# A change to a kernel

A Trainium2 kernel in Tile for eight cores. Each change is traced through the code before it is run; then its result is given, and at the end why.

## The inputs

From the reference program:

~~~python
D_MODEL = 1024
BATCH = 1
SEQ = 512
DEPTH = 1
N_META = 16
RET_HEADS = 4
RET_QK_HEAD = 128
RET_V_HEAD = 256
RET_CHUNK = 128
ROPE_BASE = 10000.0
HY_WIDTH = D_MODEL
HY_SHORT_CONV = 3
HY_EMB_DIM = 33
HY_FILTER_ORDER = 64
HY_FAST_DECAY_PCT = 0.3
HY_SLOW_DECAY_PCT = 1.5
HY_DECAY_TARGET = 1e-2
N_EXPERTS = 16
EC_CAPACITY = 2
D_FF_EXPERT = 2 * D_MODEL
RMS_EPS = 1e-6
RET_QK_W = RET_HEADS * RET_QK_HEAD
RET_V_W = RET_HEADS * RET_V_HEAD
IN_SPLITS = (RET_QK_W, RET_QK_W, RET_V_W, RET_V_W, 3 * HY_WIDTH, D_MODEL, D_MODEL)
IN_PROJ_W = sum(IN_SPLITS)
kernel_name = 'hybrid_retention_hyena_ecmoe_encoder'
~~~

The reference program's inputs, by name, type and shape, before any split over the cores:

~~~text
x: bfloat16 [1, 512, 1024]
meta_tokens: bfloat16 [16, 1024]
norm1_g: bfloat16 [1, 1024]
w_in: bfloat16 [1, 1024, 8192]
ret_decay_fwd: bfloat16 [1, 4]
ret_decay_bwd: bfloat16 [1, 4]
ret_head_norm_g: bfloat16 [1, 1024]
w_ret_out: bfloat16 [1, 1024, 1024]
hy_conv_w: bfloat16 [1, 3, 3072]
hy_conv_b: bfloat16 [1, 3072]
hy_filt_w1: bfloat16 [1, 33, 64]
hy_filt_b1: bfloat16 [1, 64]
hy_filt_w2: bfloat16 [1, 64, 64]
hy_filt_b2: bfloat16 [1, 64]
hy_filt_w3: bfloat16 [1, 64, 64]
hy_filt_b3: bfloat16 [1, 64]
hy_filt_freq: bfloat16 [1, 64]
hy_filt_w4: bfloat16 [1, 64, 2048]
hy_skip: bfloat16 [1, 1024]
w_hy_out: bfloat16 [1, 1024, 1024]
w_o: bfloat16 [1, 1024, 1024]
norm2_g: bfloat16 [1, 1024]
w_router: bfloat16 [1, 1024, 16]
w_exp_gate: bfloat16 [1, 16, 1024, 2048]
w_exp_up: bfloat16 [1, 16, 1024, 2048]
w_exp_down: bfloat16 [1, 16, 2048, 1024]
final_norm_g: bfloat16 [1024]
~~~

## The kernel

This version passes the check below.

~~~python
import contextlib
import math
import ml_dtypes
import numpy as np
import concourse.bass as bass
import concourse.tile as tile
from concourse import mybir
T = 528
D = 1024
NE = 16
CAP = 66
FF = 2048
NCORE = 8
EPS = 1e-6
BF = mybir.dt.bfloat16
F16 = mybir.dt.float16
F32 = mybir.dt.float32
ALU = mybir.AluOpType
ACTF = mybir.ActivationFunctionType
AX = mybir.AxisListType
C8 = ("core_a", "core_b", "hbm")
K_D = 0
K_CA = 5
K_SA = 10
K_CAN = 15
K_TOK = 20
K_INV = 25
K_MB = 30
K_MBV = 31
K_ID = 32
K_SEL = K_ID + 128
K_FE = K_SEL + 66
K_SGN = K_FE + 66
NCF = K_SGN + 1
NW1 = 5
NW2 = 9
MAGIC = 12582912.0
TWO_PI = 2.0 * math.pi
class Placed:
    def __init__(self, pool, order=(), base=0):
        self.pool, self.at, self.end = pool, {}, base
        for name, size in order:
            self.place(name, size)
    def place(self, key, size):
        self.at[key] = self.end
        self.end += (size + 31) // 32 * 32
    def tile(self, shape, dt, name, tag=None, bufs=1):
        key = tag or name
        size = int(np.prod(shape[1:])) * (4 if dt == F32 else 2)
        if key not in self.at:
            self.place(key, ((size + 31) // 32 * 32) * bufs)
        kw = dict(tag=tag) if tag else {}
        return self.pool.tile(list(shape), dt, name=name, bufs=bufs, offset=self.at[key], **kw)
def input_shard_spec():
    return {
        "w_ret_out": (None, None, C8),
        "w_hy_out": (None, None, C8),
        "w_o": (None, None, C8),
        "hy_skip": (None, C8),
        "w_router": (None, C8, None),
        "final_norm_g": (C8,),
        "w_exp_gate": (None, C8, None, None),
        "w_exp_up": (None, C8, None, None),
        "w_exp_down": (None, C8, None, None),
    }
def _tables():
    p = np.arange(128)
    t = np.arange(T, dtype=np.float64)
    tn = t / (T - 1)
    fr = np.linspace(1e-4, 15, 16)
    a2 = (2 * np.pi * t / T)[:, None] * fr[None, :]
    feat = np.concatenate([tn[:, None], np.cos(a2), -np.sin(a2)], -1).T
    cf = np.zeros((NCORE, 128, NCF), np.float32)
    for r in range(NCORE):
        for j in range(5):
            n = 128 * j + p
            th = np.pi * (2 * n + 1) / 1056
            sc = -2.0 / 1056 * (n < T)
            cf[r, :, K_CA + j] = np.cos(th / 2) * sc
            cf[r, :, K_SA + j] = np.sin(th / 2) * sc
            cf[r, :, K_CAN + j] = -np.cos(th / 2) * sc
            tok = 16 + n if j < 4 else p
            cf[r, :, K_TOK + j] = tok
            cf[r, :, K_D + j] = (r % 2) * 264.0
            if j == 4:
                cf[r, :, K_INV + j] = np.where(p < 16, 0.0, 10000.0)
        cf[r, :, K_MB] = math.log(128.0 ** -0.5)
        cf[r, :, K_MBV] = np.where(p < 16, math.log(128.0 ** -0.5), -30000.0)
        cf[r, :, K_ID:K_ID + 128] = np.eye(128)
        for i in range(50):
            cf[r, i, K_SEL + 16 + i] = 1.0
        for i in range(16):
            cf[r, (66 if r == 0 else 50) + i, K_SEL + i] = 1.0
        cf[r, :, K_SGN] = 1.0 - 2.0 * (p % 2)
        cf[r, 0:33, K_FE:K_FE + 66] = feat[:, 66 * r:66 * r + 66]
    inv = 10000.0 ** (-np.arange(64) / 64.0)
    ang = inv[:, None] * t[None, :]
    cos, sin = np.cos(ang), np.sin(ang)
    mx, mn = math.log(1e-2) / 0.3, math.log(1e-2) / 1.5
    deltas = np.abs(np.linspace(mn, mx, D))
    winp = np.zeros((640, D))
    winp[:T] = np.exp(-tn[:, None] * deltas[None, :])
    ch = np.zeros((NCORE, 128, 1056 + 640), np.float16)
    for r in range(NCORE):
        ch[r, :64, 0:T] = cos
        ch[r, 64:, 0:T] = cos
        ch[r, :64, T:2 * T] = sin
        ch[r, 64:, T:2 * T] = -sin
        ch[r, :, 1056:] = winp[:, r * 128:(r + 1) * 128].reshape(5, 128, 128).transpose(1, 0, 2).reshape(128, 640)
    k = np.arange(T)
    ph = np.pi * ((np.outer(2 * k + 1, 2 * k + 1)) % 4224) / 2112
    dft = (-np.cos(ph)).astype(np.float16)
    dft0 = np.ascontiguousarray(dft[:512].reshape(4, 128, T).transpose(1, 0, 2))
    dft1 = np.ascontiguousarray(dft[512:])
    return cf, ch, dft0, dft1
def kernel(tc: tile.TileContext, ins: dict, outs: list) -> None:
    nc = tc.nc
    G = [list(range(8))]
    pid = nc.partition_id()
    half = pid % 2
    head = pid // 2
    cf_np, ch_np, dft0_np, dft1_np = _tables()
    cf_d = nc.inline_tensor(cf_np, name="cfd")
    ch_d = nc.inline_tensor(ch_np, name="chd")
    dft0_d = nc.inline_tensor(dft0_np, name="dftd0")
    dft1_d = nc.inline_tensor(dft1_np, name="dftd1")
    V, S, P, TE = nc.vector, nc.scalar, nc.gpsimd, nc.tensor
    sync_dep = mybir.DependencyInfo(mybir.DependencyClass.Sync, mybir.DependencyReason.DATA)
    ET = mybir.EngineType
    with contextlib.ExitStack() as es:
        sb = es.enter_context(tc.sbuf_pool(name="sb", bufs=1))
        wp = es.enter_context(tc.sbuf_pool(name="wp", bufs=NW1))
        ps = es.enter_context(tc.psum_pool(name="ps", bufs=1))
        def big(name="big", bufs=3):
            return ps.tile([128, 2, 512], F32, tag="big", bufs=bufs, name=name)
        def flat(t):
            return t[:].rearrange("p a b -> p (a b)")
        def small(shape=(128, 512), dt=F32, name="small"):
            return ps.tile(list(shape), dt, tag="small", bufs=2, name=name)
        def warm(n, k=512, wmat=None):
            pw_ = small(name="warm")
            if wmat is None:
                wmat = wo[:].rearrange("p c f -> p (c f)")
            for _ in range(n):
                TE.matmul(pw_[:, 0:k], wmat[:, 0:128], wmat[:, 0:k], start=True, stop=True)
        def rsqrt(out, in_):
            S.activation(out, in_, ACTF.Ln)
            S.activation(out, out, ACTF.Exp, scale=-0.5)
        LNEXP, SILU = "natural_log_exp_and_others", "silu_and_others"
        evXF = sb.tile([128, 8, 8, 66], F16, name="evXF")
        hT = evXF[:].rearrange("p c r f -> p c (r f)")
        evFv = evXF[:].rearrange("p c r f -> p (c r f)")[:, 0:4160].rearrange("p (q r f) -> p q r f", q=4, r=8).bitcast(BF)
        evF = [evFv[:, j] for j in range(4)]
        evHD = sb.tile([64, 640], F16, name="evHD")
        evHDv = evHD[:, 0:T].rearrange("p (r f) -> p r f", r=8)
        evA = sb.tile([128, 8, 528], F16, name="evA")
        evBH = sb.tile([128, 8, 640], F16, name="evBH")
        evB = evBH[:, :, 0:528]
        evH = evBH[:].bitcast(BF)
        evH4 = sb.tile([128, 8, 128], BF, name="evH4")
        P.memset(evH4[:], 0.0)
        evM = sb.tile([128, 8, 528], F16, name="evM")
        evP = sb.tile([128, 8, 85], F32, name="evP")
        evG = sb.tile([CAP, 8, 4], F32, name="evG")
        evY0 = sb.tile([CAP, 8, 128], BF, name="evY0")
        evY1 = sb.tile([CAP, 8, 128], BF, name="evY1")
        area = es.enter_context(tc.sbuf_pool(name="area", bufs=1))
        cc = es.enter_context(tc.collective(
            replica_groups=G, sems=17,
            shared_outs=[evXF[:], evHDv, evA[:], evB[:, :, 0:272], evB[:, :, 272:T], evM[:, :, 0:272], evM[:, :, 272:T], evP[:], evH[:, :, 0:512], evH4[0:16], evG[:], evY0[:], evY1[:], *evF]))
        sems = cc.sems
        es.enter_context(tc.manual_schedule(engines={ET.PE, ET.Activation, ET.DVE, ET.Pool, ET.SP}))
        ea = Placed(area, (
            ("hx", 2048), ("xn", 2048), ("hxT", 1056), ("wu1", 2048), ("wkk", 2048), ("wq", 2048), ("wg", 4096),
            ("hTq", 4224), ("wu2", 2048), ("wv", 4096), ("ch", 3392), ("wu0", 2048), ("mk", 5280), ("xn2", 5280),
            ("v", 2560), ("PT", 2640), ("kT", 1056), ("qT", 528), ("sg", 2112), ("osq", 1056), ("rso", 1056), ("csq", 1056)))
        def allgather(ev, mine, i, pat="R p c f -> S p (R c) f"):
            cc.remote_dma_broadcast_einops(ev, mine, remote_sem=sems[i], repeat=pat)
            cc.wait_inc(sems[i], 16, acquire=[ev])
        S.preload_act_table_set(LNEXP)
        dft = ea.tile([128, 2, 5, 640], F16, name="dft")
        S.dma_start(out=dft[:, 0, 0:2, 0:T], in_=dft0_d[:, 0:2, :])
        hx = ea.tile([82, D], BF, name="hx")
        xin = ins["x"][0]
        nc.sync.dma_start(out=hx[0:50, :], in_=xin[bass.ds(pid * 66, 50), :])
        nc.sync.dma_start(out=hx[50:66, :], in_=xin[bass.ds(((pid + 6) % 7) * 66 + 50, 16), :])
        nc.sync.dma_start(out=hx[66:82, :], in_=ins["meta_tokens"][:, :])
        cf = sb.tile([128, NCF], F32, name="cf")
        nc.sync.dma_start(out=cf[:], in_=cf_d[bass.ds(pid, 1), :, :].rearrange("a p f -> (a p) f"))
        prm0 = ea.tile([32, 128], BF, name="prm0")
        V.memset(prm0[:], 0.0)
        prm = ea.tile([32, 128], BF, name="prm")
        V.memset(prm[:], 0.0)
        S.dma_start(out=prm0[0:8, :], in_=ins["norm1_g"][0].rearrange("(c p) -> c p", p=128))
        mlp = ea.tile([64, 192], BF, name="mlp")
        mlpb = ea.tile([64, 4], BF, name="mlpb")
        mk = ea.tile([128, 5, 264], F32, name="mk")
        mk2 = ea.tile([128, 5, 264], F32, name="mk2", tag="xn2")
        P.iota(mk[:, 0:4, :], pattern=[[-128, 4], [1, 264]], base=-16, channel_multiplier=-1, allow_small_or_imprecise_dtypes=True)
        P.iota(mk[:, 4, :], pattern=[[1, 264]], base=0, channel_multiplier=-1, allow_small_or_imprecise_dtypes=True)
        dec = ea.tile([128, 2], BF, name="dec")
        P.dma_start(out=dec[:, 0:1], in_=ins["ret_decay_fwd"][0:1, bass.ds(head, 1)].to_broadcast([128, 1]))
        P.dma_start(out=dec[:, 1:2], in_=ins["ret_decay_bwd"][0:1, bass.ds(head, 1)].to_broadcast([128, 1]))
        P.dma_start(out=mlp[0:33, 0:64], in_=ins["hy_filt_w1"][0])
        for i, n in ((0, "hy_filt_b1"), (3, "hy_filt_freq")):
            P.dma_start(out=mlpb[:, i:i + 1], in_=ins[n][0].rearrange("(p o) -> p o", o=1))
        win_t = ins["w_in"][0].rearrange("(c p) f -> p c f", p=128)
        hist = []
        def wdma(out, in_, depth=5):
            d = nc.sync.dma_start(out=out, in_=in_)
            if len(hist) >= depth:
                tc.add_manual_dep(d.ins, hist[-depth].ins.name, sync_dep, reason="pace")
            hist.append(d)
        def wload(name, off, n):
            t = ea.tile([128, 8, n], BF, name=name)
            wdma(t[:], win_t[:, :, off])
            return t
        wu = [None] * 3
        wu[1] = wload("wu1", bass.ds(pid * 128 + 4096, 128), 128)
        nc.sync.dma_start(out=mlp[:, 64:128], in_=ins["hy_filt_w2"][0])
        nc.sync.dma_start(out=mlp[:, 128:192], in_=ins["hy_filt_w3"][0])
        for i, n in ((1, "hy_filt_b2"), (2, "hy_filt_b3")):
            nc.sync.dma_start(out=mlpb[:, i:i + 1], in_=ins[n][0].rearrange("(p o) -> p o", o=1))
        wdma(dft[:, 0, 2:4, 0:T], dft0_d[:, 2:4, :])
        V.memset(evHD[:, T:640], 0.0)
        ones_b = sb.tile([128, 128], BF, name="ones_b")
        V.memset(ones_b[:], 1.0 / 256)
        id16 = ea.tile([128, 128], F16, name="id16")
        V.tensor_copy(id16[:], cf[:, K_ID:K_ID + 128])
        idb = ea.tile([32, 32], BF, name="idb")
        V.tensor_copy(idb[:], cf[0:32, K_ID:K_ID + 32])
        sel = ea.tile([82, 66], F16, name="sel")
        V.tensor_copy(sel[:], cf[0:82, K_SEL:K_SEL + 66])
        st = ea.tile([82, 4], F32, name="st")
        xn = ea.tile([82, D], F16, name="xn")
        S.activation(xn[:], hx[:], ACTF.Square, accum_out=st[:, 0:1])
        V.tensor_scalar(st[:, 1:2], st[:, 0:1], 1.0 / D, EPS, ALU.mult, ALU.add)
        rsqrt(st[:, 2:3], st[:, 1:2])
        pp = small([128, 1024], BF, name="pp")
        TE.transpose(pp[:, 0:32], prm0[:], idb[:])
        pf = sb.tile([128, 40], F32, name="pf")
        V.tensor_copy(pf[:, 0:8], pp[:, 0:8])
        V.tensor_scalar(xn[:], hx[:], st[:, 2:3], None, ALU.mult)
        hxT = ea.tile([128, 8, 66], F16, name="hxT")
        for hh in range(2):
            px = small(name="pxT")
            for c in range(4):
                TE.matmul(px[:, 66 * c:66 * c + 66], xn[:, 128 * (4 * hh + c):128 * (4 * hh + c) + 128], sel[:], start=True, stop=True)
            hx_op = V.tensor_tensor(hxT[:, 4 * hh:4 * hh + 4, :], px[:, 0:264].rearrange("p (c f) -> p c f", c=4),
                            pf[:, 4 * hh:4 * hh + 4].unsqueeze(2).to_broadcast([128, 4, 66]), ALU.mult)
        allgather(evXF[:], hxT[:], 0, "R p c f -> S p c R f")
        wg = wload("wg", bass.ds(head * 256 + 2048, 256), 256)
        tc.add_manual_dep(hist[-1].ins, hx_op.ins.name, sync_dep, reason="exchange first")
        nc.sync.dma_start(out=prm[8:17, :],
                          in_=ins["hy_conv_w"][0].rearrange("k (s f) -> (k s) f", s=3)[:, bass.ds(pid * 128, 128)])
        nc.sync.dma_start(out=prm[17:20, :], in_=ins["hy_conv_b"][0].rearrange("(s f) -> s f", s=3)[:, bass.ds(pid * 128, 128)])
        nc.sync.dma_start(out=prm[20:21, :], in_=ins["hy_skip"][:, :])
        nc.sync.dma_start(out=prm[21:22, :], in_=ins["norm2_g"][0:1, bass.ds(pid * 128, 128)])
        nc.sync.dma_start(out=prm[22:30, :], in_=ins["norm2_g"][0].rearrange("(c p) -> c p", p=128))
        retg = ea.tile([128, 2], BF, name="retg")
        P.dma_start(out=retg[:], in_=ins["ret_head_norm_g"][0, bass.ds(head * 256, 256)].rearrange("(p o) -> p o", o=2))
        w4 = ea.tile([64, 2, 128], BF, name="w4")
        wdma(w4[:], ins["hy_filt_w4"][0].rearrange("k (i f) -> k i f", i=2)[:, :, bass.ds(pid * 128, 128)])
        wkk = wload("wkk", bass.ds(head * 128 + 512, 128), 128)
        ch = ea.tile([128, 1696], F16, name="ch")
        wdma(ch[:], ch_d[bass.ds(pid, 1), :, :].rearrange("a p f -> (a p) f"))
        wq = wload("wq", bass.ds(head * 128, 128), 128)
        wu[2] = wload("wu2", bass.ds(pid * 128 + 5120, 128), 128)
        wv = wload("wv", bass.ds(head * 256 + 1024, 256), 256)
        wu[0] = wload("wu0", bass.ds(pid * 128 + 3072, 128), 128)
        cosk, sink, win = ch[:, 0:T], ch[:, T:2 * T], ch[:, 1056:1696]
        P.memset(dft[:, :, 0:4, T:640], 0.0)
        V.memset(dft[:, :, 4, :], 0.0)
        wdma(dft[0:16, 0, 4, 0:T], dft1_d[:, :])
        wro = sb.tile([128, 4, 2, 128], BF, name="wro")
        wdma(wro[:], ins["w_ret_out"][0].rearrange("(h p s) f -> p h s f", h=4, s=2))
        wga = wload("wga", bass.ds(pid * 128 + 6144, 128), 128)
        wgb = wload("wgb", bass.ds(pid * 128 + 7168, 128), 128)
        who = sb.tile([128, 8, 128], BF, name="who")
        wdma(who[:], ins["w_hy_out"][0].rearrange("(c p) f -> p c f", p=128))
        xo = sb.tile([128, 5, 128], BF, name="xo")
        V.memset(xo[:, 4, :], 0.0)
        wdma(xo[:, 0:4, :], xin.rearrange("(j p) f -> p j f", p=128)[:, :, bass.ds(pid * 128, 128)])
        P.dma_start(out=xo[0:16, 4, :], in_=ins["meta_tokens"][:, bass.ds(pid * 128, 128)])
        wo = sb.tile([128, 8, 128], BF, name="wo")
        wdma(wo[:], ins["w_o"][0].rearrange("(c p) f -> p c f", p=128))
        wrb = sb.tile([128, NE], BF, name="wrb")
        P.dma_start(out=wrb[:], in_=ins["w_router"][0])
        gfb = sb.tile([128, 128], BF, name="gfb")
        P.dma_start(out=gfb[:], in_=ins["final_norm_g"].rearrange("(o f) -> o f", o=1).to_broadcast([128, 128]))
        wgu = {}
        wdn = {}
        pieces = []
        for e in range(2):
            for f4 in range(4):
                pieces += [(e, f4, 0), (e, f4, 1)]
            for f4 in range(4):
                pieces.append((e, f4, 2))
        def wpiece(i, pool):
            e, f4, m = pieces[i]
            sh = [128, 8, 512] if m < 2 else [128, 4, 1024]
            t = area.tile(sh, BF, name="wa%d" % i, offset=8192 * pool) if isinstance(pool, int) else \
                pool.tile(sh, BF, tag="w", name="w")
            if m < 2:
                src = ins[("w_exp_gate", "w_exp_up")[m]][0, e].rearrange("(c p) f -> p c f", p=128)
                for hh in range(4):
                    wdma(t[:, 2 * hh:2 * hh + 2, :], src[:, 2 * hh:2 * hh + 2, 512 * f4:512 * f4 + 512], 4 if i < 12 else 6)
                wgu[e, f4, m] = t
            else:
                src = ins["w_exp_down"][0, e].rearrange("(c p) f -> p c f", p=128)
                for hh in range(4):
                    wdma(t[:, hh, :], src[:, 4 * f4 + hh, :], 4 if i < 12 else 6)
                wdn[e, f4] = t
        for i in range(NW1):
            wpiece(i, wp)
        V.tensor_scalar(mk[:], mk[:], cf[:, K_D:K_D + 1], None, ALU.add)
        lgt = ea.tile([128, 8], F32, name="lgt")
        V.tensor_copy(lgt[:, 0:2], dec[:])
        V.tensor_scalar(lgt[:, 2:4], lgt[:, 0:2], -1.0, None, ALU.mult)
        V.tensor_tensor(lgt[:, 2:4], lgt[:, 2:4], lgt[:, 0:2], ALU.min)
        S.activation(lgt[:, 4:6], lgt[:, 2:4], ACTF.Exp)
        S.activation(lgt[:, 4:6], lgt[:, 4:6], ACTF.Ln, bias=1.0)
        mlpf = ea.tile([64, 196], F32, name="mlpf")
        V.tensor_copy(mlpf[0:33, 0:64], mlp[0:33, 0:64])
        V.tensor_copy(mlpf[:, 192:196], mlpb[:])
        V.tensor_copy(mlpf[:, 64:192], mlp[:, 64:192])
        V.tensor_scalar(lgt[:, 2:4], lgt[:, 0:2], 0.0, None, ALU.min)
        V.tensor_tensor(lgt[:, 2:4], lgt[:, 2:4], lgt[:, 4:6], ALU.subtract)
        V.tensor_scalar(lgt[:, 3:4], lgt[:, 3:4], -1.0, None, ALU.mult)
        def win_cols(j):
            return slice(16 + 128 * j, 144 + 128 * j) if j < 4 else slice(0, 128)
        def proj(w, wsel=slice(0, 128)):
            f = flat(big("pj"))
            for a, b in ((0, 512), (512, T)):
                for c in range(8):
                    TE.matmul(f[:, a:b], w[:, c, wsel], hT[:, c, a:b], start=(c == 0), stop=(c == 7))
            return f
        S.preload_act_table_set(SILU)
        hd = cf[0:33, K_FE:K_FE + 66]
        hd3 = ea.tile([64, 1, 66], F16, name="hd3")
        def layer(l, hd):
            kdim = 64 if l else 33
            pm = small(name="pm")
            TE.matmul(pm[0:64, 0:66], mlpf[0:kdim, 64 * l:64 * l + 64], hd, start=True, stop=True)
            va = ea.tile([64, 66], F32, tag="mlpv", name="va", bufs=2)
            vn = ea.tile([64, 66], F32, tag="mlpn", name="vn", bufs=2)
            V.tensor_scalar(va[:], pm[0:64, 0:66], mlpf[:, 192 + l:193 + l], mlpf[:, 195:196], ALU.add, ALU.mult)
            V.tensor_scalar(vn[:], va[:], 1.0 / TWO_PI, MAGIC, ALU.mult, ALU.add)
            V.tensor_scalar(vn[:], vn[:], MAGIC, -TWO_PI, ALU.subtract, ALU.mult)
            V.tensor_tensor(va[:], va[:], vn[:], ALU.add)
            V.tensor_scalar(va[:], va[:], 3.1415925, -3.1415925, ALU.min, ALU.max)
            if l == 2:
                S.activation(hd3[:, 0, :], va[:], ACTF.Sin)
                return None
            hdt = ea.tile([64, 66], F32, tag="mlph", name="hdt", bufs=2)
            S.activation(hdt[:], va[:], ACTF.Sin)
            return hdt[:]
        hd1 = layer(0, hd)
        warm(14, 128, id16)
        V.tensor_scalar(mk2[:], mk[:], lgt[:, 3:4], None, ALU.mult)
        hTq = ea.tile([128, 8, 264], F16, name="hTq")
        V.tensor_copy(hTq[:], hT[:, :, bass.ds(half * 264, 264)])
        f1 = proj(wu[1])
        V.scalar_tensor_tensor(mk[:], mk[:], lgt[:, 2:3], mk2[:], ALU.mult, ALU.min)
        hd2 = layer(1, hd1)
        pp2 = small([128, 1024], BF, name="pp2")
        TE.transpose(pp2[:, 0:32], prm[:], idb[:])
        V.tensor_copy(pf[:, 8:32], pp2[:, 8:32])
        pft = pf[:, 8:20].rearrange("p (q s) -> p q s", s=3)
        V.tensor_scalar(pft[:, :, 0:2], pft[:, :, 0:2], 0.125, None, ALU.mult)
        V.tensor_copy(pf[:, 32:34], retg[:])
        V.tensor_scalar(pf[:, 32:34], pf[:, 32:34], 1.0 / 16, None, ALU.mult)
        uct = ea.tile([128, 3, T], F16, name="uct")
        uc = [uct[:, s, :] for s in range(3)]
        def conv(s, f):
            S.activation(uc[s], f[:, 0:T], ACTF.Identity, bias=pf[:, 17 + s:18 + s], scale=pf[:, 11 + s:12 + s])
            V.scalar_tensor_tensor(uc[s][:, 1:T], f[:, 0:T - 1], pf[:, 8 + s:9 + s], uc[s][:, 1:T], ALU.mult, ALU.add)
            V.scalar_tensor_tensor(uc[s][:, 0:T - 1], f[:, 1:T], pf[:, 14 + s:15 + s], uc[s][:, 0:T - 1], ALU.mult, ALU.add)
        sg = ea.tile([128, 2, 264], F32, name="sg")
        pg = big("pg")
        wg_s = wg[:].rearrange("p c (f s) -> p c s f", s=2)
        for s in range(2):
            for c in range(8):
                TE.matmul(pg[:, s, 0:264], wg_s[:, c, s, :], hTq[:, c, :], start=(c == 0), stop=(c == 7))
        layer(2, hd2)
        allgather(evHDv, hd3[:], 1)
        conv(1, f1)
        S.activation(sg[:], pg[:, :, 0:264], ACTF.Silu)
        S.preload_act_table_set(LNEXP)
        csq = ea.tile([128, 2, 264], F16, name="csq")
        V.tensor_copy(csq[:, 0, :], cosk[:, bass.ds(half * 264, 264)])
        V.tensor_copy(csq[:, 1, :], sink[:, bass.ds(half * 264, 264)])
        hw = ea.tile([128, 5, 2, 128], F16, name="hw")
        hpm = ea.tile([128, 5, 2, 128], F16, name="hpm")
        def filt(j):
            pm = flat(big("pw"))
            TE.matmul(pm[:, 0:256], evHD[:, 128 * j:128 * j + 128], w4[:].rearrange("p a b -> p (a b)"), start=True, stop=True)
            V.tensor_tensor(hw[:, j, :, :], pm[:, 0:256].rearrange("p (a b) -> p a b", a=2),
                            win[:, 128 * j:128 * j + 128].unsqueeze(1).to_broadcast([128, 2, 128]), ALU.mult)
        kT = ea.tile([128, T], F16, name="kT")
        qT = ea.tile([128, 264], F16, name="qT")
        rt = ea.tile([128, 4, T], F16, name="rt", tag="xn2")
        def rotate(dst, f, n, cos_, sin_, slot):
            t1 = rt[:, slot, :]
            t2 = rt[:, slot + 1, :]
            V.tensor_tensor(t1[:, 0:n], f[:, 0:n], cos_(slice(0, 128)), ALU.mult)
            V.tensor_tensor(t2[0:64, 0:n], f[64:128, 0:n], sin_(slice(64, 128)), ALU.mult)
            V.tensor_tensor(t2[64:128, 0:n], f[0:64, 0:n], sin_(slice(0, 64)), ALU.mult)
            V.tensor_tensor(dst, t1[:, 0:n], t2[:, 0:n], ALU.add)
        fk = proj(wkk)
        pq = big("pq")
        for c in range(8):
            TE.matmul(pq[:, 0, 0:264], wq[:, c, :], hTq[:, c, :], start=(c == 0), stop=(c == 7))
        rotate(kT[:], fk, T, lambda p: cosk[p, :], lambda p: sink[p, :], 0)
        f2 = proj(wu[2])
        rotate(qT[:], flat(pq), 264, lambda p: csq[p, 0, :], lambda p: csq[p, 1, :], 2)
        conv(2, f2)
        S.activation(mk[:, 0:4, :], mk[:, 0:4, :], ACTF.Exp, bias=cf[:, K_MB:K_MB + 1])
        S.activation(mk[:, 4, :], mk[:, 4, :], ACTF.Exp, bias=cf[:, K_MBV:K_MBV + 1])
        z = ea.tile([128, 640], F16, name="z")
        P.memset(z[:, T:640], 0.0)
        V.tensor_tensor(z[:, 0:T], uc[1], uc[2], ALU.mult)
        for j in range(5):
            m = slice(0, 128) if j < 4 else slice(0, 16)
            P.tensor_scalar(dft[m, 1, j, 0:T], dft[m, 0, j, 0:T][:, ::-1],
                            cf[m, K_SGN:K_SGN + 1], None, ALU.mult)
        v = ea.tile([128, 5, 256], F16, name="v")
        for j in range(5):
            pv_ = small(name="pv_")
            for c in range(8):
                TE.matmul(pv_[:, 0:256], hT[:, c, win_cols(j)], wv[:, c, :], start=(c == 0), stop=(c == 7))
            S.copy(v[:, j, :], pv_[:, 0:256])
            filt(j)
        PT = ea.tile([128, 5, 264], F16, name="PT")
        def scores(j):
            pS = small(name="pS")
            TE.matmul(pS[:, 0:264], kT[:, win_cols(j)], qT[:], start=True, stop=True)
            V.tensor_tensor(PT[:, j, :], pS[:, 0:264], mk[:, j, :], ALU.mult)
        scores(0)
        scores(1)
        f0 = proj(wu[0])
        scores(2)
        scores(3)
        pz = small([128, 1024], F16, name="pz")
        for j in range(5):
            TE.transpose(pz[:, 128 * j:128 * j + 128], z[:, 128 * j:128 * j + 128], id16[:])
        zT = ea.tile([128, 640], F16, name="zT")
        S.copy(zT[:], pz[:, 0:640])
        scores(4)
        V.memset(hw[0:1, 0, 1, :], 0.0)
        V.tensor_tensor(hpm[:, :, 0, :], hw[:, :, 0, :], hw[:, :, 1, :], ALU.add)
        V.tensor_tensor(hpm[:, :, 1, :], hw[:, :, 0, :], hw[:, :, 1, :], ALU.subtract)
        for s in range(2):
            V.tensor_scalar(sg[:, s, :], sg[:, s, :], pf[:, 32 + s:33 + s], None, ALU.mult)
        Gs = ea.tile([128, 2, 5, 128], F16, name="Gs")
        Zs = ea.tile([128, 2, 5, 128], F16, name="Zs")
        def zspec(w):
            f = flat(big("zf"))
            for kt in range(5):
                for j in range(5):
                    TE.matmul(f[:, 128 * kt:128 * kt + 128], dft[:, w, j, 128 * kt:128 * kt + 128],
                              zT[:, 128 * j:128 * j + 128], start=(j == 0), stop=(j == 4))
            S.copy(Zs[:, w, :, :], f[:, 0:640].rearrange("p (a b) -> p a b", a=5))
        po = big("po")
        v_s = v[:].rearrange("p j (f s) -> p j s f", s=2)
        for s in range(2):
            for j in range(5):
                TE.matmul(po[:, s, 0:264], v_s[:, j, s, :], PT[:, j, :], start=(j == 0), stop=(j == 4))
        osq = ea.tile([128, 2, 264], BF, name="osq")
        S.activation(osq[:], po[:, :, 0:264], ACTF.Square)
        V.tensor_tensor(sg[:], po[:, :, 0:264], sg[:], ALU.mult)
        zspec(0)
        pn = small(name="pn")
        for s in range(2):
            TE.matmul(pn[:, 0:264], ones_b[:], osq[:, s, :], start=(s == 0), stop=(s == 1))
        rso = ea.tile([128, 264], F32, name="rso")
        V.tensor_scalar(rso[:], pn[:, 0:264], EPS, None, ALU.add)
        rsqrt(rso[:], rso[:])
        At = sb.tile([128, 1, T], F16, name="At", tag="am")
        for s in range(2):
            V.tensor_tensor(At[:, 0, 264 * s:264 * s + 264], sg[:, s, :], rso[:], ALU.mult)
        allgather(evA[:], At[:], 2)
        def spectrum(kt):
            pc = small(name="pc")
            for w in range(2):
                for j in range(5):
                    TE.matmul(pc[:, 256 * w:256 * w + 256], dft[:, w, j, 128 * kt:128 * kt + 128],
                              hpm[:, j, :, :].rearrange("p a b -> p (a b)"), start=(j == 0), stop=(j == 4))
            t1 = ea.tile([128, 2, 128], F32, tag="gt", name="t1", bufs=2)
            S.activation(t1[:, 0, :], pc[:, 0:128], ACTF.Identity, scale=cf[:, K_CA + kt:K_CA + kt + 1])
            S.activation(t1[:, 1, :], pc[:, 128:256], ACTF.Identity, scale=cf[:, K_SA + kt:K_SA + kt + 1])
            V.scalar_tensor_tensor(Gs[:, 0, kt, :], pc[:, 256:384], cf[:, K_SA + kt:K_SA + kt + 1], t1[:, 0, :], ALU.mult, ALU.add)
            V.scalar_tensor_tensor(Gs[:, 1, kt, :], pc[:, 384:512], cf[:, K_CAN + kt:K_CAN + kt + 1], t1[:, 1, :], ALU.mult, ALU.add)
        Y = ea.tile([128, 2, 5, 128], F16, name="Y")
        tm = ea.tile([128, 4, 5, 128], F16, name="tm")
        zspec(1)
        for kt in range(5):
            spectrum(kt)
            if kt in (2, 4):
                a, b = (0, 3) if kt == 2 else (3, 5)
                V.tensor_tensor(tm[:, 0, a:b], Zs[:, 0, a:b], Gs[:, 0, a:b], ALU.mult)
                V.tensor_tensor(tm[:, 1, a:b], Zs[:, 0, a:b], Gs[:, 1, a:b], ALU.mult)
                V.tensor_tensor(tm[:, 2, a:b], Zs[:, 1, a:b], Gs[:, 1, a:b], ALU.mult)
                V.tensor_tensor(tm[:, 3, a:b], Zs[:, 1, a:b], Gs[:, 0, a:b], ALU.mult)
                V.tensor_tensor(Y[:, 0, a:b], tm[:, 0, a:b], tm[:, 2, a:b], ALU.add)
                V.tensor_tensor(Y[:, 1, a:b], tm[:, 3, a:b], tm[:, 1, a:b], ALU.subtract)
        conv(0, f0)
        ga = sb.tile([128, 2, T], F16, name="ga")
        S.preload_act_table_set(SILU)
        f = proj(wga)
        S.activation(ga[:, 0, :], f[:, 0:T], ACTF.Tanh, scale=0.5)
        Bt = sb.tile([128, 1, T], F16, name="Bt", tag="bf")
        bt = ea.tile([128, T], F16, name="bt")
        HV = ((0, 272), (272, T))
        for i, (a, b) in enumerate(HV):
            py = big("py")
            for w in range(2):
                for kt in range(5):
                    TE.matmul(py[:, 0, 0:b - a], Y[:, w, kt, :], dft[:, w, kt, a:b], start=(w == 0 and kt == 0), stop=(w == 1 and kt == 4))
            V.scalar_tensor_tensor(bt[:, a:b], z[:, a:b], pf[:, 20:21], py[:, 0, 0:b - a], ALU.mult, ALU.add)
            V.tensor_tensor(Bt[:, 0, a:b], bt[:, a:b], uc[0][:, a:b], ALU.mult)
            allgather(evB[:, :, a:b], Bt[:, :, a:b], (3, 12)[i])
        f = proj(wgb)
        S.activation(ga[:, 1, :], f[:, 0:T], ACTF.Tanh, scale=0.5)
        S.preload_act_table_set(LNEXP)
        for i, sc in enumerate((2.0, 8.0)):
            V.tensor_scalar(ga[:, i, :], ga[:, i, :], 0.5 * sc, 0.5 * sc, ALU.mult, ALU.add)
        ra = Placed(area, base=NW2 * 8192)
        la = Placed(area, base=NW2 * 8192)
        for i in range(NW1, 24):
            k = (i - NW1) % (NW1 + NW2)
            wpiece(i, wp if k >= NW2 else k)
        gav = ga[:].rearrange("p i (a b) -> p i a b", a=2)
        idx_b = sb.tile([128, 128], BF, name="idx_b")
        V.tensor_copy(idx_b[:], cf[:, K_ID:K_ID + 128])
        pa = big("pa")
        m1 = ra.tile([128, 2, 264], F32, name="m1", tag="m1")
        for s2 in range(2):
            for h in range(4):
                for s in range(2):
                    TE.matmul(pa[:, s2, 0:264], wro[:, h, s, :], evA[:, 2 * h + s2, 264 * s:264 * s + 264],
                              start=(h == 0 and s == 0), stop=(h == 3 and s == 1))
        V.tensor_tensor(m1[:], pa[:, :, 0:264], gav[:, 0], ALU.mult)
        Mt = sb.tile([128, 1, T], F16, name="Mt", tag="am")
        m2 = ra.tile([128, T], F32, name="m2", tag="m2")
        m1f = m1[:].rearrange("p a b -> p (a b)")
        for i, (a, b) in enumerate(HV):
            pb = small(name="pb")
            for c in range(8):
                TE.matmul(pb[:, 0:b - a], who[:, c, :], evB[:, c, a:b], start=(c == 0), stop=(c == 7))
            V.tensor_tensor(m2[:, a:b], pb[:, 0:b - a], ga[:, 1, a:b], ALU.mult)
            V.tensor_tensor(Mt[:, 0, a:b], m1f[:, a:b], m2[:, a:b], ALU.add)
            allgather(evM[:, :, a:b], Mt[:, :, a:b], (4, 13)[i])
        tokr = ra.tile([128, T], F32, name="tokr")
        P.iota(tokr[:, 0:512], pattern=[[1, 512]], base=16, channel_multiplier=0, allow_small_or_imprecise_dtypes=True)
        P.iota(tokr[:, 512:T], pattern=[[1, 16]], base=0, channel_multiplier=0, allow_small_or_imprecise_dtypes=True)
        i66 = ra.tile([128, CAP], F32, name="i66")
        P.iota(i66[:], pattern=[[1, CAP]], base=0, channel_multiplier=0, allow_small_or_imprecise_dtypes=True)
        tri = ra.tile([128, 128], F32, name="tri")
        V.tensor_scalar(tri[:], tokr[:, 0:128], cf[:, K_TOK:K_TOK + 1], None, ALU.is_gt)
        tx = sb.tile([CAP, 512], F16, name="tx")
        V.tensor_copy(tx[:], tokr[0:CAP, 0:512])
        wr = ra.tile([128, NE], F32, name="wr")
        V.tensor_scalar(wr[:], wrb[:], pf[:, 21:22], None, ALU.mult)
        one_b = ra.tile([128, 1], BF, name="one_b")
        V.memset(one_b[:], 1.0)
        C = ra.tile([128, 2, 5, T], BF, name="C")
        Dg = ra.tile([128, 2, 5, 128], BF, name="Dg")
        P.memset(C[:, :, 4, :], 0.0)
        P.memset(Dg[:, :, 4, :], 0.0)
        part = sb.tile([128, 1, 85], F32, name="part")
        P.memset(part[:], 0.0)
        tg = sb.tile([128, 5, 2, 2], F16, name="tg")
        for e in range(2):
            P.tensor_copy(tg[:, :, e, 0], cf[:, K_TOK:K_TOK + 5])
        pxo = small([128, 1024], BF, name="pxo")
        for j in range(5):
            TE.transpose(pxo[:, 128 * j:128 * j + 128], xo[:, j, :], idx_b[:])
        xoT = ra.tile([128, T], BF, name="xoT")
        V.tensor_copy(xoT[:, 0:256], pxo[:, 0:256])
        V.tensor_copy(xoT[:, 256:272], pxo[:, 512:T])
        V.tensor_copy(xoT[:, 272:T], pxo[:, 256:512])
        warm(6)
        h2T = ra.tile([128, T], F32, name="h2T", tag="m2")
        sqT = ra.tile([128, T], BF, name="sqT", tag="sqT")
        pl = small(name="pl")
        pht = [big("pht0"), big("pht1")]
        TC = (slice(0, 128), slice(128, 256), slice(272, 400), slice(400, T), slice(256, 272))
        for h_ in range(2):
            if h_ == 1:
                warm(4)
            for a, n, t0 in ((0, 256, 16), (256, 16, 0)) if h_ == 0 else ((0, 256, 272),):
                for c in range(8):
                    TE.matmul(pht[h_][:, 0, a:a + n], wo[:, c, :], evM[:, c, t0:t0 + n], start=(c == 0), stop=(c == 7))
        for h_, (a, b) in enumerate(HV):
            V.scalar_tensor_tensor(h2T[:, a:b], pht[h_][:, 0, 0:b - a], 8.0, xoT[:, a:b], ALU.mult, ALU.add)
            S.activation(sqT[:, a:b], h2T[:, a:b], ACTF.Square)
        for j in (0, 1, 4, 2, 3):
            n = 128 if j < 4 else 16
            TE.matmul(pl[0:n, 16 * j:16 * j + 16], h2T[:, TC[j]], wr[:], start=True, stop=True)
        for j in range(5):
            n = 128 if j < 4 else 16
            TE.matmul(pl[0:n, 80 + j:81 + j], sqT[:, TC[j]], one_b[:], start=True, stop=True)
        V.tensor_copy(part[:, 0, 0:64], pl[:, 0:64])
        V.tensor_copy(part[0:16, 0, 64:80], pl[0:16, 64:80])
        V.tensor_copy(part[:, 0, 80:84], pl[:, 80:84])
        V.tensor_copy(part[0:16, 0, 84:85], pl[0:16, 84:85])
        allgather(evP[:], part[:], 5)
        h2 = sb.tile([128, 5, 128], F32, name="h2")
        h2b = sb.tile([128, 1, 640], BF, name="h2b")
        def h2_tile(j):
            ph = big("ph")
            for c in range(8):
                TE.matmul(ph[:, 0, 0:128], evM[:, c, win_cols(j)], wo[:, c, :], start=(c == 0), stop=(c == 7))
            V.scalar_tensor_tensor(h2[:, j, :], ph[:, 0, 0:128], 8.0, xo[:, j, :], ALU.mult, ALU.add)
        for j in range(2):
            h2_tile(j)
        lg = ra.tile([128, 85], F32, name="lg")
        V.tensor_reduce(lg[:], evP[:].rearrange("p r f -> p f r"), AX.X, ALU.add)
        rs = sb.tile([128, 5], F32, name="rs")
        V.tensor_scalar(rs[:], lg[:, 80:85], 1.0 / D, EPS, ALU.mult, ALU.add)
        rsqrt(rs[:], rs[:])
        for j in range(2, 5):
            h2_tile(j)
        warm(13)
        l3 = lg[:, 0:80].rearrange("p (j e) -> p j e", j=5)
        sm = ra.tile([128, 3, 5], F32, name="sm")
        V.tensor_tensor(l3, l3, rs[:].unsqueeze(2).to_broadcast([128, 5, NE]), ALU.mult)
        V.tensor_reduce(sm[:, 0, :], l3, AX.X, ALU.max)
        V.tensor_tensor(l3, l3, sm[:, 0, :].unsqueeze(2).to_broadcast([128, 5, NE]), ALU.subtract)
        S.activation(l3, l3, ACTF.Exp)
        for j in range(5):
            S.activation(h2b[:, 0, 128 * j:128 * j + 128], h2[:, j, :], ACTF.Identity, scale=rs[:, j:j + 1])
        allgather(evH[:, :, 0:512], h2b[:, :, 0:512], 6)
        allgather(evH4[0:16], h2b[0:16, :, 512:640], 14)
        V.tensor_reduce(sm[:, 1, :], l3, AX.X, ALU.add)
        V.reciprocal(sm[:, 2, :], sm[:, 1, :])
        ao = sb.tile([128, 2, 5], F32, name="ao")
        V.tensor_tensor(ao[:], l3[:, :, bass.ds(pid * 2, 2)].rearrange("p j e -> p e j"),
                        sm[:, 2, :].unsqueeze(1).to_broadcast([128, 2, 5]), ALU.mult)
        abc = ra.tile([128, 2, T], F32, name="abc")
        P01 = sb.tile([128, 2, 5, CAP], BF, name="P01")
        rk = ra.tile([128, 2, 5], F32, name="rk")
        for e in range(2):
            pabf = flat(big("pab"))
            for j in range(5):
                o, n = (512 + 128 * j, 128) if j < 4 else (496, 16)
                TE.matmul(pabf[:, o:o + n], ao[:, e, j:j + 1].to_broadcast([128, 128]),
                          cf[:, K_ID:K_ID + n], start=True, stop=True)
            if e == 0:
                V.tensor_copy(abc[:, e, 0:264], pabf[:, 496:760])
                S.copy(abc[:, e, 264:T], pabf[:, 760:1024])
            else:
                S.copy(abc[:, e, :], pabf[:, 496:1024])
        S.preload_act_table_set(SILU)
        warm(5)
        def compare(e):
            for j in range(5):
                m, n = (slice(0, 128), 144 + 128 * j) if j < 4 else (slice(0, 16), 16)
                V.tensor_scalar(C[m, e, j, 0:n], abc[m, e, 0:n], ao[m, e, j:j + 1], None, ALU.is_lt)
                if n < T:
                    V.tensor_scalar(C[m, e, j, n:T], abc[m, e, n:T], ao[m, e, j:j + 1], None, ALU.is_le)
            for j in range(5):
                m, n = (slice(0, 128), 128) if j < 4 else (slice(0, 16), 16)
                V.scalar_tensor_tensor(Dg[m, e, j, 0:n], abc[m, e, win_cols(j)][:, 0:n], ao[m, e, j:j + 1],
                                       tri[m, 0:n], ALU.is_equal, ALU.mult)
        def rank(e):
            pr = small(name="pr")
            for j in range(5):
                for i in range(5):
                    TE.matmul(pr[:, i:i + 1], C[:, e, j, win_cols(i)], one_b[:], start=(j == 0 and i == 0), stop=False)
            for i in range(5):
                TE.matmul(pr[:, i:i + 1], Dg[:, e, i, :], one_b[:], start=False, stop=(i == 4))
            V.tensor_tensor(rk[:, e, :], pr[:, 0:5], cf[:, K_INV:K_INV + 5], ALU.add)
            V.tensor_tensor(P01[:, e], i66[:].unsqueeze(1).to_broadcast([128, 5, CAP]),
                            rk[:, e, :].unsqueeze(2).to_broadcast([128, 5, CAP]), ALU.is_equal)
        xe = sb.tile([128, 2, 8, CAP], BF, name="xe")
        def gather(e):
            for hh in range(2):
                px = small(name="px")
                for c in range(4):
                    for j in range(5):
                        TE.matmul(px[:, CAP * c:CAP * c + CAP], (evH[:, 4 * hh + c, 128 * j:128 * j + 128] if j < 4 else evH4[:, 4 * hh + c, :]), P01[:, e, j, :],
                                  start=(j == 0), stop=(j == 4))
                V.tensor_tensor(xe[:, e, 4 * hh:4 * hh + 4, :], px[:, 0:264].rearrange("p (c f) -> p c f", c=4),
                                pf[:, 22 + 4 * hh:26 + 4 * hh].unsqueeze(2).to_broadcast([128, 4, CAP]), ALU.mult)
        compare(0)
        rank(0)
        gather(0)
        idg = sb.tile([CAP, 1, 4], F32, name="idg")
        def index():
            pi = small(name="pi")
            V.tensor_copy(tg[:, :, :, 1].rearrange("p j e -> p e j"), ao[:])
            for e in range(2):
                for j in range(5):
                    TE.matmul(pi[0:CAP, 2 * e:2 * e + 2], P01[:, e, j, :], tg[:, j, e, :], start=(j == 0), stop=(j == 4))
            V.tensor_copy(idg[:, 0, :], pi[0:CAP, 0:4])
            allgather(evG[:], idg[:], 7)
        evMf = evM[:].rearrange("p r f -> p (r f)")
        hids = [evMf[:, 1056 * e:1056 * e + 1056].bitcast(BF).rearrange("p (a b) -> p a b", a=16) for e in range(2)]
        sls = [evMf[:, 2112 + 528 * i:2640 + 528 * i].bitcast(F32) for i in range(2)]
        def gate_up(e, f4):
            hid = hids[e]
            pgu = big("pgu")
            for m in range(2):
                w = wgu[e, f4, m]
                for f in range(4):
                    for c in range(8):
                        TE.matmul(pgu[:, m, CAP * f:CAP * f + CAP], w[:, c, 128 * f:128 * f + 128], xe[:, e, c, :],
                                  start=(c == 0), stop=(c == 7))
            sl = sls[f4 % 2]
            S.activation(sl, pgu[:, 0, 0:264], ACTF.Silu)
            V.tensor_tensor(hid[:, 4 * f4:4 * f4 + 4, :].rearrange("p a b -> p (a b)"), sl, pgu[:, 1, 0:264], ALU.mult)
        compare(1)
        gate_up(0, 0)
        gate_up(0, 1)
        rank(1)
        gate_up(0, 2)
        gather(1)
        gate_up(0, 3)
        PgT = la.tile([CAP, 16, 512], BF, name="PgT")
        def onehot(i):
            r, e = divmod(i, 2)
            V.tensor_scalar(PgT[:, i, :], tx[:], evG[:, r, 2 * e:2 * e + 1], evG[:, r, 2 * e + 1:2 * e + 2],
                            ALU.is_equal, ALU.mult)
        h3 = la.tile([128, 4, 128], F32, name="h3")
        def combine(e, ev, pacc, j):
            for r in range(8):
                TE.matmul(pacc, PgT[:, 2 * r + e, 128 * j:128 * j + 128], ev[:, r, :], start=(r == 0), stop=(r == 7))
        for e in range(2):
            hid = hids[e]
            if e == 1:
                for f4 in range(1, 4):
                    gate_up(1, f4)
            if e == 1:
                S.preload_act_table_set(LNEXP)
            ye = la.tile([CAP, 8, 128], BF, name="ye%d" % e)
            if e == 0:
                pye = big("pye")
                for n in range(8):
                    if n == 4:
                        index()
                    for f in range(16):
                        TE.matmul(pye[:, n // 4, CAP * (n % 4):CAP * (n % 4) + CAP], wdn[e, f // 4][:, f % 4, 128 * n:128 * n + 128],
                                  hid[:, f, :], start=(f == 0), stop=(f == 15))
                yT = la.tile([128, 8, CAP], BF, name="yT")
                V.tensor_copy(yT[:, 0:4, :].rearrange("p a b -> p (a b)"), pye[:, 0, 0:264])
                S.copy(yT[:, 4:8, :].rearrange("p a b -> p (a b)"), pye[:, 1, 0:264])
                gate_up(1, 0)
                ptr = small([128, 1024], BF, name="ptr")
                for n in range(8):
                    TE.transpose(ptr[0:CAP, 128 * n:128 * n + 128], yT[:, n, :], idx_b[:])
                V.tensor_copy(ye[:].rearrange("p a b -> p (a b)"), ptr[0:CAP, :])
                for i in range(16):
                    onehot(i)
            else:
                pye = big("pye")
                for f4 in range(3):
                    for f in range(4):
                        for n in range(8):
                            TE.matmul(pye[:, n // 4, CAP * (n % 4):CAP * (n % 4) + CAP], wdn[e, f4][:, f, 128 * n:128 * n + 128],
                                      hid[:, 4 * f4 + f, :], start=(f4 == 0 and f == 0 and n % 4 == 0), stop=(f4 == 2 and f == 3 and n % 4 == 3))
                    if f4 == 0:
                        for j in range(4):
                            pacc = small(name="pacc")
                            combine(0, evY0, pacc[:, 0:128], j)
                            V.tensor_tensor(h3[:, j, :], pacc[:, 0:128], h2[:, j, :], ALU.add)
                yT = la.tile([128, 8, CAP], BF, name="yT1")
                V.tensor_copy(yT[:, 0:4, :].rearrange("p a b -> p (a b)"), pye[:, 0, 0:264])
                S.copy(yT[:, 4:8, :].rearrange("p a b -> p (a b)"), pye[:, 1, 0:264])
                pyn = [big("pyn0"), big("pyn1")]
                for f in range(4):
                    for n in range(2):
                        TE.matmul(pyn[n][0:CAP, 0, :], hid[:, 12 + f, :], wdn[e, 3][:, f, 512 * n:512 * n + 512],
                                  start=(f == 0), stop=(f == 3))
                    if f == 1:
                        for n in range(8):
                            TE.matmul(pyn[n // 4][0:CAP, 0, 128 * (n % 4):128 * (n % 4) + 128], yT[:, n, :], idx_b[:],
                                      start=False, stop=False)
                V.tensor_copy(ye[:, 0:4, :].rearrange("p a b -> p (a b)"), pyn[0][0:CAP, 0, :])
                S.copy(ye[:, 4:8, :].rearrange("p a b -> p (a b)"), pyn[1][0:CAP, 0, :])
            ev = (evY0, evY1)[e]
            cc.remote_dma_broadcast_einops(ev[:], ye[:], remote_sem=sems[8 + e], rearrange="R p S d -> S p R d")
            cc.wait_inc(sems[8 + e], 16, acquire=[ev[:]])
        warm(8)
        fin = sb.tile([128, 4, 130], BF, name="fin", tag="bf")
        fss = sb.tile([128, 4], F32, name="fss")
        junk4 = la.tile([128, 128], F32, name="junk4")
        fs = la.tile([128, 4, 4], F32, name="fs")
        ot = evA[:].rearrange("p r f -> p (r f)")[:, 0:4 * D].rearrange("p (j f) -> p j f", j=4).bitcast(BF)
        for j in range(4):
            pacc = small(name="pacc")
            combine(1, evY1, pacc[:, 0:128], j)
            V.tensor_tensor(h3[:, j, :], pacc[:, 0:128], h3[:, j, :], ALU.add)
            S.activation(junk4[:], h3[:, j, :], ACTF.Square, accum_out=fss[:, j:j + 1])
            V.tensor_tensor(fin[:, j, 0:128], h3[:, j, :], gfb[:], ALU.mult)
            V.tensor_copy(fin[:, j, 128:129], fss[:, j:j + 1])
            V.tensor_tensor(fin[:, j, 129:130], fss[:, j:j + 1], fin[:, j, 128:129], ALU.subtract)
            allgather(evF[j], fin[:, j:j + 1, :], (10, 11, 15, 16)[j])
        for j in range(4):
            V.tensor_reduce(fs[:, j, 0:1], evF[j][:, :, 128:130], AX.XY, ALU.add)
            V.tensor_scalar(fs[:, j, 1:2], fs[:, j, 0:1], 1.0 / D, EPS, ALU.mult, ALU.add)
            rsqrt(fs[:, j, 1:2], fs[:, j, 1:2])
        for j in range(4):
            V.tensor_scalar(ot[:, j, :].rearrange("p (r d) -> p r d", r=8), evF[j][:, :, 0:128],
                            fs[:, j, 1:2], None, ALU.mult)
            (nc.sync, S)[j % 2].dma_start(out=outs[0][0, 128 * j:128 * j + 128, :], in_=ot[:, j, :])
~~~

## The check

Each version is built for the chip and then run in the instruction-level simulator with its race detector on. The run must end, and the outputs must be finite and agree with the reference within bounds. A version can fail by a data race, a semaphore race, a deadlock, NaN or inf, wrong values, a read of memory that it has not written, or a refusal by the build. The simulator fills memory that was never written with NaN and refuses most reads of bytes that still belong to an earlier tile. Tile gives a tile its slot at its first write; tiles of one tag take their slots in the order in which the code first writes them, while other ready work may be reordered; a deadlock over slots is found when the kernel is built. The race detector takes semaphore waits and drains, with what follows from them, as order. Queue order serves between TensorE's matmuls and transposes, except in the row-tile case below; on another engine it does not order a compute instruction's write after an earlier compute instruction's read, whatever the distance. It also counts as data races, when nothing orders them, two engines on one PSUM bank and 32-partition quadrant, reads included; two matmuls from different row tiles of one tiling mode into one bank and quadrant; and two Pool instructions in which different Q7 cores both read or both write the same 16 partitions, the cores being counted from each operand's start partition. A wait on an engine's compute instruction covers its earlier compute instructions. Most reads of SBUF or PSUM bytes last written under another tensor's name are refused, padding included.

## Change 1, to the kernel above

~~~diff
--- before.py
+++ after.py
@@ -309,7 +309,11 @@
             else:
                 src = ins["w_exp_down"][0, e].rearrange("(c p) f -> p c f", p=128)
                 for hh in range(4):
-                    wdma(t[:, hh, :], src[:, 4 * f4 + hh, :], 4 if i < 12 else 6)
+                    if i == 23 and hh == 3:
+                        for n in range(2):
+                            wdma(t[:, hh, 512 * n:512 * n + 512], src[:, 4 * f4 + hh, 512 * n:512 * n + 512], 6)
+                    else:
+                        wdma(t[:, hh, :], src[:, 4 * f4 + hh, :], 4 if i < 12 else 6)
                 wdn[e, f4] = t
         for i in range(NW1):
             wpiece(i, wp)
@@ -777,31 +781,31 @@
                         for n in range(8):
                             TE.matmul(pyn[n // 4][0:CAP, 0, 128 * (n % 4):128 * (n % 4) + 128], yT[:, n, :], idx_b[:],
                                       start=False, stop=False)
-                V.tensor_copy(ye[:, 0:4, :].rearrange("p a b -> p (a b)"), pyn[0][0:CAP, 0, :])
-                S.copy(ye[:, 4:8, :].rearrange("p a b -> p (a b)"), pyn[1][0:CAP, 0, :])
+                yf = ye[:].rearrange("p a b -> p (a b)")
+                S.copy(yf[:, 0:512], pyn[0][0:CAP, 0, :])
+                V.tensor_copy(yf[:, 512:752], pyn[1][0:CAP, 0, 0:240])
+                S.copy(yf[:, 752:1024], pyn[1][0:CAP, 0, 240:512])
             ev = (evY0, evY1)[e]
             cc.remote_dma_broadcast_einops(ev[:], ye[:], remote_sem=sems[8 + e], rearrange="R p S d -> S p R d")
             cc.wait_inc(sems[8 + e], 16, acquire=[ev[:]])
         warm(8)
         fin = sb.tile([128, 4, 130], BF, name="fin", tag="bf")
-        fss = sb.tile([128, 4], F32, name="fss")
         junk4 = la.tile([128, 128], F32, name="junk4")
         fs = la.tile([128, 4, 4], F32, name="fs")
+        V.memset(fs[:], EPS)
         ot = evA[:].rearrange("p r f -> p (r f)")[:, 0:4 * D].rearrange("p (j f) -> p j f", j=4).bitcast(BF)
         for j in range(4):
             pacc = small(name="pacc")
             combine(1, evY1, pacc[:, 0:128], j)
             V.tensor_tensor(h3[:, j, :], pacc[:, 0:128], h3[:, j, :], ALU.add)
-            S.activation(junk4[:], h3[:, j, :], ACTF.Square, accum_out=fss[:, j:j + 1])
+            S.activation(junk4[:], h3[:, j, :], ACTF.Square, accum_out=fin[:, j, 128:130].bitcast(F32))
             V.tensor_tensor(fin[:, j, 0:128], h3[:, j, :], gfb[:], ALU.mult)
-            V.tensor_copy(fin[:, j, 128:129], fss[:, j:j + 1])
-            V.tensor_tensor(fin[:, j, 129:130], fss[:, j:j + 1], fin[:, j, 128:129], ALU.subtract)
-            allgather(evF[j], fin[:, j:j + 1, :], (10, 11, 15, 16)[j])
+            allgather(evF[j].bitcast(F32), fin[:, j:j + 1, :].bitcast(F32), (10, 11, 15, 16)[j])
         for j in range(4):
-            V.tensor_reduce(fs[:, j, 0:1], evF[j][:, :, 128:130], AX.XY, ALU.add)
-            V.tensor_scalar(fs[:, j, 1:2], fs[:, j, 0:1], 1.0 / D, EPS, ALU.mult, ALU.add)
-            rsqrt(fs[:, j, 1:2], fs[:, j, 1:2])
-        for j in range(4):
+            S.activation(junk4[:, 0:8], evF[j][:, :, 128:130].bitcast(F32).rearrange("p r o -> p (r o)"), ACTF.Identity,
+                         accum_out=fs[:, j, 0:1])
+            S.activation(fs[:, j, 1:2], fs[:, j, 0:1], ACTF.Ln, scale=1.0 / D, bias=fs[:, 0, 3:4])
+            S.activation(fs[:, j, 1:2], fs[:, j, 1:2], ACTF.Exp, scale=-0.5)
             V.tensor_scalar(ot[:, j, :].rearrange("p (r d) -> p r d", r=8), evF[j][:, :, 0:128],
                             fs[:, j, 1:2], None, ALU.mult)
-            (nc.sync, S)[j % 2].dma_start(out=outs[0][0, 128 * j:128 * j + 128, :], in_=ot[:, j, :])
+            nc.sync.dma_start(out=outs[0][0, 128 * j:128 * j + 128, :], in_=ot[:, j, :])
~~~

### Trace

1. Diff, in order.
 - Weight loads: piece 23's last `wdma` (hh 3) becomes two, columns 0:512 and 512:1024, both at depth 6.
 - `ye` for e = 1: three copies through `yf`. S takes 0:512 from `pyn[0]`, V takes 512:752 from `pyn[1]` columns 0:240, S takes 752:1024 from `pyn[1]` columns 240:512.
 - `fss` is dropped, and `V.memset(fs[:], EPS)` is added.
 - The Square accumulator goes to `fin[:, j, 128:130].bitcast(F32)`; the two V splitting operations are removed.
 - The gather of `evF[j]` uses F32 views on both sides, semaphores 10, 11, 15, 16 as before.
 - The reduce and scale on V become an Identity activation with `accum_out`, then Ln with scale and pointer bias, then Exp. The two last loops merge, and all four output DMAs go to `nc.sync`.

2. Piece 23 is (1, 3, 2), a down piece. With NW1 = 5 and NW2 = 9, k = (23 - 5) % 14 = 4, so the tile sits at offset 4 * 8192 in `area`. The two halves cover t[:, 3, 0:512] and t[:, 3, 512:1024], 1024 bytes per partition each, with matching source slices. Does the pacing break? `hist` grows by one entry, so the second half waits on the DMA six back, which was issued earlier. No later `wdma` exists. The matmuls on `wdn[1, 3]` with columns 0:512 and 512:1024 read one tile whose writers are tracked, so both halves are awaited.

3. Do the three copies cover `ye`? 512 + 240 + 272 = 1024, and the `pyn[1]` columns run 0:240 and 240:512. The flattening `p a b -> p (a b)` matches the old 0:4 and 4:8 blocks. Complete.

4. Do V and S collide in PSUM? `pyn[0]` and `pyn[1]` are separate `big` tiles of two banks each, so S on `pyn[0]` beside V on `pyn[1]` touches different banks. The second S copy and the V copy share bank 0 of `pyn[1]` on quadrants 0 to 2. The Trainium skill states that ScalarE and VectorE reads of one bank and quadrant raise a collision even on disjoint columns, so an order is needed. Tile's bank tracking serialises two engines on one bank of one tensor, and both copies name one tile. S therefore waits for V here. V depends only on the matmuls, so this forms no cycle. The `abc` split for e = 0 has the same shape: 496:760 on V and 760:1024 on S both enter bank 1.

5. Does `fs` sit on live bytes? In `la` from base 73728: `PgT` 16384, `h3` to 18432, `ye0` to 20480, `yT` (1056) to 21536, `ye1` to 23584, `yT1` to 24640, `junk4` to 25152, `fs` 64 to 25216. In `ra` the range 22880 to 27104 is `abc`, last read by `compare(1)`. That is on V, far before the memset, and tile release orders the reuse. The memset fills all of `fs`, 16 values per partition, with EPS. Later writes touch columns 0 and 1 only, so `fs[:, 0, 3:4]` keeps EPS for the bias read. Tile puts the wait from V to S.

6. Is the accumulator's destination legal? `fin` is [128, 4, 130] BF, so row j starts at 260j bytes and the accumulator at 260j + 256: 256, 516, 776, 1036. All are multiples of 4, and the last ends at 1040, the end of the tile. Two bf16 elements become one F32 in SBUF, which ScalarE may write. `fin` uses tag "bf" after `Bt` (1056 bytes). The first writer is now S instead of V, and the release of `Bt` still waits on its gathers and readers, all long past. The accumulator overwrites: `st[:, 0:1]` is taken from an unwritten tile in the same manner at the top of the kernel.

7. Does the gather send half-written data? V writes bytes 0 to 255 of row j and S writes 256 to 259. The gather reads the whole row under the same tile name, so it waits for both. The removed V operations were the only readers of `fss`, so no other wait is lost.

8. Views in the gather: `fin[:, j:j+1, :]` [128, 1, 130] becomes [128, 1, 65]. `evF[j]` [128, 8, 130] becomes [128, 8, 65]; its start is 2080j bytes, its row step 260 bytes and its partition step 8448 bytes, all multiples of 4. The pattern "R p c f -> S p (R c) f" gives 8 rows of 65. Can a pair of bf16 values look like an F32 NaN? The upper half of each little-endian pair is a finite bf16 and supplies the exponent, so no. The opposite danger, the low half of an F32 sum read as bf16 NaN, is avoided because columns 128:130 are never read as bf16.

9. Does `shared_outs` accept the F32 view? It lists `*evF` as BF views, and the gather now passes a recast of exactly those bytes of `evXF`. Whether the collective matches by bytes or by the exact pattern and dtype is in lines not printed. Address, extent and tensor name are equal. This stays a residual doubt, not a finding.

10. Final reads: `evF[j][:, :, 128:130].bitcast(F32)` is [128, 8, 1] with step 65; merging `r o` with o = 1 gives [128, 8]. The output `junk4[:, 0:8]` is [128, 8] F32. The acquire in `wait_inc` names the same bytes, so this S read and the V read of 0:128 come after the arrival of all 16 increments.

11. S chain for j = 0: Identity writes `fs[:, 0, 0:1]` through the accumulator, Ln reads it, Exp works in place on column 1, and V reads column 1. ScalarE back to back does not make the accumulator's result safe for the next instruction: the Trainium skill measured a stale accumulator used as scale. Tile emits the semaphore for this tracked read-after-write. For j = 3 the same holds at column group 3, and the bias still comes from row 0. Earlier `junk4` writes are never read, and Tile also tracks their overwrite.

12. Values: Ln(sum / 1024 + EPS) then Exp(-0.5 x) equals the former rsqrt. The sum is of eight F32 partials, at least as exact as the former hi and lo split. `LNEXP` is loaded before e = 1's down matmuls, and the Trainium skill lists exp and ln in it and cheap functions in every set.

13. Outputs: `ot[:, j, :]` is written by V and read by one `nc.sync` DMA; the four rows are disjoint in `evA`. Each DMA waits for its own V operation, and no later instruction waits on a missing one.

14. Weighing: no certain fault was found. The riskiest access is the shared bank of `pyn[1]` by V and S, closed by Tile's same-bank ordering within a tile. The recast gather destination comes next, open only as to the builder's matching; a refusal there would be the first failure if one occurs. The forecast is a pass.

Verdict before the run: it passes the check (chance of passing: 82 in 100).

### Result

The version passed the check.

## Why change 1 passed

A near version produced NaN or inf:

~~~text
concourse.bass_interp.WorkerFailure: Worker process crashed during simulation: 1 (exit code 1), 2 (exit code 1), 3 (exit code 1), 4 (exit code 1), 5 (exit code 1), 6 (exit code 1), 7 (exit code 1), 8 (exit code 1)
Worker 1 raised bass_rust.NonfiniteError: fin_2243 has 1 nan elements, 0.006009615384615385%
(The other workers' errors are in this exception's `raised`, and on stderr.)
~~~

From that version to this one:

~~~diff
--- before.py
+++ after.py
@@ -801,5 +801,5 @@
             S.activation(junk4[:], h3[:, j, :], ACTF.Square, accum_out=fin[:, j, 128:130].bitcast(F32))
             V.tensor_tensor(fin[:, j, 0:128], h3[:, j, :], gfb[:], ALU.mult)
-            allgather(evF[j], fin[:, j:j + 1, :], (10, 11, 15, 16)[j])
+            allgather(evF[j].bitcast(F32), fin[:, j:j + 1, :].bitcast(F32), (10, 11, 15, 16)[j])
         for j in range(4):
             S.activation(junk4[:, 0:8], evF[j][:, :, 128:130].bitcast(F32).rearrange("p r o -> p (r o)"), ACTF.Identity,
~~~

The risk lies in the bytes that `accum_out=fin[:, j, 128:130].bitcast(F32)` leaves in a BF tile. Read as bf16, the upper half of that F32 sum is an ordinary number. The lower half is sixteen mantissa bits, and where the eight that fall on the bf16 exponent are all ones with a nonzero fraction, the element is NaN.

The near version sent `allgather(evF[j], fin[:, j:j + 1, :], ...)`. Its message counts one NaN in `fin` at 0.006009615384615385%, which is one element of 16640, or 128 * 130: exactly one row slice j viewed as bf16. The finite check therefore follows the operand's dtype; that rule comes from the message. The message does not name the instruction, but the gather's source is the only access to `fin` of that size (V's product writes 128 * 128 elements), and its line is the only one that differs.

Here `fin[:, j:j + 1, :].bitcast(F32)` makes each row 65 words. Word 64 is the finite sum. Words 0 to 63 pair finite bf16 values whose upper element supplies the exponent, so none is NaN. Both ends are recast alike, the bytes moved are unchanged, and the later reads take 128:130 as F32 and 0:128 as bf16. A NaN pattern in a plain copy would probably do no harm on a chip (not run).

The trace in hindsight. The forecast was right. Step 8 decided it: it named the low half of an F32 sum read as bf16 NaN and found that no read does so. The line behind that is the recast gather. Recounted: column pieces of 512, 240 and 272, `fs` at 25152 to 25216 inside `abc` at 22880 to 27104, accumulators at 256, 516, 776 and 1036, and rows of 65 words all hold. Step 9 rested on unprinted lines about matching a recast destination with `shared_outs`; the pass settles that it is accepted. Step 4's order between V and S on `pyn[1]` stood as well.

To carry over. When an F32 value is stored inside a bf16 tile by a bitcast, check the dtype of every later access to those bytes, transfers included: the low half can read as a bf16 NaN and trip the simulator's finite check.
